# A change to a kernel

A Trainium2 kernel in raw Bass. Each change is traced through the code before it is run; then its result is given, and at the end why.

## The inputs

From the reference program:

~~~python
D_MODEL = 1024
BATCH = 1
SEQ = 2048
DEPTH = 1
DEC_BATCH = 1
DEC_SEQ = 32
PAST_LEN = 1024
CHUNK = 64
WINDOW = 128
WIN_CHUNKS = WINDOW // CHUNK
HEAD_DIM = 64
ATTN_WIDTH = D_MODEL // 2
N_HEADS = ATTN_WIDTH // HEAD_DIM
KV_HEADS = 2
GROUP = N_HEADS // KV_HEADS
KV_WIDTH = KV_HEADS * HEAD_DIM
LRU_WIDTH = D_MODEL // 2
LRU_HEADS = 8
LRU_BLOCK = LRU_WIDTH // LRU_HEADS
CONV_WIDTH = 4
RG_C = 8.0
MIX_WIDTH = ATTN_WIDTH + LRU_WIDTH
IN_COLS = ATTN_WIDTH + 2 * KV_WIDTH + 2 * LRU_WIDTH
D_FF = 4 * D_MODEL
EPS = 1e-6
NEG = -1e30
kernel_name = "hybrid_swa_sink_rglru_stream_step"
_drawn_inputs = setup_inputs
def setup_inputs(seed: int = 0) -> dict:
    key = jax.random.key(seed)
    ks = jax.random.split(key, 24)
    f = jnp.float32
    nrm = lambda k, s, sc: jax.random.normal(k, s, f) * sc
    a0 = jax.random.uniform(ks[13], (DEPTH, LRU_WIDTH), f, 0.9, 0.999)
    sa = a0 ** (1.0 / RG_C)
    lam = jnp.log(sa) - jnp.log1p(-sa)
    return {
        "x_prompt": nrm(ks[0], (BATCH, SEQ, D_MODEL), 1.0),
        "x_sample": nrm(ks[1], (DEC_BATCH, DEC_SEQ, D_MODEL), 1.0),
        "cache_k": nrm(ks[2], (DEPTH, DEC_BATCH, WINDOW, KV_HEADS, HEAD_DIM), 1.0),
        "cache_v": nrm(ks[3], (DEPTH, DEC_BATCH, WINDOW, KV_HEADS, HEAD_DIM), 1.0),
        "state_conv": nrm(ks[4], (DEPTH, DEC_BATCH, CONV_WIDTH - 1, LRU_WIDTH), 1.0),
        "state_lru": nrm(ks[5], (DEPTH, DEC_BATCH, LRU_WIDTH), 0.5),
        "norm_mix_g": 1.0 + nrm(ks[6], (DEPTH, D_MODEL), 0.02),
        "w_in": nrm(ks[7], (DEPTH, D_MODEL, IN_COLS), D_MODEL ** -0.5),
        "attn_sinks": nrm(ks[8], (DEPTH, N_HEADS), 0.5),
        "conv_w": nrm(ks[9], (DEPTH, CONV_WIDTH, LRU_WIDTH), CONV_WIDTH ** -0.5),
        "conv_b": nrm(ks[10], (DEPTH, LRU_WIDTH), 0.02),
        "gate_a_w": nrm(ks[11], (DEPTH, LRU_HEADS, LRU_BLOCK, LRU_BLOCK), LRU_BLOCK ** -0.5),
        "gate_a_b": nrm(ks[12], (DEPTH, LRU_WIDTH), 0.02),
        "gate_x_w": nrm(ks[14], (DEPTH, LRU_HEADS, LRU_BLOCK, LRU_BLOCK), LRU_BLOCK ** -0.5),
        "gate_x_b": nrm(ks[15], (DEPTH, LRU_WIDTH), 0.02),
        "lru_lambda": lam,
        "w_out": nrm(ks[16], (DEPTH, MIX_WIDTH, D_MODEL), MIX_WIDTH ** -0.5),
        "norm_ffn_g": 1.0 + nrm(ks[17], (DEPTH, D_MODEL), 0.02),
        "w_up": nrm(ks[18], (DEPTH, D_MODEL, D_FF), D_MODEL ** -0.5),
        "w_down": nrm(ks[19], (DEPTH, D_FF, D_MODEL), D_FF ** -0.5),
        "final_norm_g": 1.0 + nrm(ks[20], (D_MODEL,), 0.02),
    }
def setup_inputs(seed=0):
    import zlib
    import numpy as np
    out = dict(_drawn_inputs(seed))
    spreads = {}
    factors = {'norm_mix_g': 2.712,
     'attn_sinks': 64.0,
     'gate_a_b': 8.0,
     'gate_x_b': 8.0,
     'norm_ffn_g': 3.241,
     'final_norm_g': 8.796}
    for name, (base, spread) in spreads.items():
        noise = np.random.default_rng([zlib.crc32(name.encode()), seed]).standard_normal(out[name].shape)
        drawn = base * np.exp(spread * noise) if base else spread * noise
        out[name] = __import__('jax').numpy.asarray(drawn.astype(out[name].dtype))
    for name, factor in factors.items():
        out[name] = (out[name] * factor).astype(out[name].dtype)
    return out
~~~

## The kernel

This version passes the check below. Parts that the changes do not touch are left out, as marked.

~~~python
from contextlib import ExitStack
import numpy as np
import concourse.bass as bass
from concourse import mybir
F32 = mybir.dt.float32
F32R = mybir.dt.float32r
ALU = mybir.AluOpType
ACT = mybir.ActivationFunctionType
AX_X = mybir.AxisListType.X
P = 128
D = 1024
SEQ = 2048
SAMPLE = 32
TOKENS = SEQ + SAMPLE
# ... lines 15 to 17 left out
KT = D // P
FF = 4 * D
FT = FF // P
LT = 4
# ... lines 22 to 27 left out
B1 = 448
NB1 = 4
FIRST = SEQ - NB1 * B1
XR, XR0 = 112, 96
B2 = 416
NB2 = TOKENS // B2
YR = 104
Z1 = 14
U1 = Z1 + 8
USES = Z1 + 16
# ... lines 38 to 43 left out
V_GMIX, V_GFFN, V_CW, V_CB, V_BA, V_BX, V_LAM, V_SC, V_SL = 0, 8, 16, 32, 36, 40, 44, 48, 60
VROWS = 64
class Chain:
    def __init__(self, eng, sem):
        self.eng, self.sem, self.base, self.n = eng, sem, 0, 0
    def link(self, ins):
        ins.then_inc(self.sem, 1)
        self.n += 1
        self.eng.wait_ge(self.sem, self.base + self.n)
# ... lines 53 to 58 left out
class Block1:
    def __init__(self, b, last=False):
        self.b, self.last = b, last
        self.first = isinstance(b, int) and b == 0
        self.n = FIRST + SAMPLE if self.first else B1
        self.xr = XR0 if self.first else XR
        self.tiles = self.n // self.xr
        self.segs = [(0, 0, FIRST), (FIRST + 3, FIRST, SAMPLE)] if self.first else [(0, 0, B1)]
        if self.first:
            self.rounds = [(0, CHUNK, CHUNK, CHUNK)]
            self.rounds += [(CHUNK * c, CHUNK, CHUNK * c, WINDOW) for c in range(1, FIRST // CHUNK)]
            self.rounds += [(FIRST, SAMPLE, K_SAMPLE, CHUNK + SAMPLE)]
        else:
            self.rounds = [(CHUNK * c, CHUNK, CHUNK * c, WINDOW) for c in range(B1 // CHUNK)]
    def before(self, each, in_first=None):
        if self.first:
            return 0
        return (each if in_first is None else in_first) + (self.b - 1) * each
    def next(self):
        return None if self.last else Block1(self.b + 1)
def use_after(n):
    return n + 1 if n < Z1 else Z1 + 2 * (n - Z1 + 1)
def build_program(nc, x_prompt, x_sample, cache_k, cache_v, state_conv, state_lru, norm_mix_g, w_in, attn_sinks,
# ... lines 82 to 85 left out
    with ctx:
        h_dram = nc.dram_tensor("h_scratch", (P, KT, TOKENS), F32, kind="Internal").ap()
        def sb(name, shape, dt=F32):
            return ctx.enter_context(nc.sbuf_tensor(name, shape, dt))
        def sem(name):
            return ctx.enter_context(nc.semaphore(name))
        raw = sb("raw", [P, 2, 2 * D])
        w_hi = [sb(f"w_hi{s}", [P, D], F32R) for s in range(2)]
        w_lo = [sb(f"w_lo{s}", [P, D], F32R) for s in range(2)]
        ident = sb("ident", [P, P])
        ones = sb("ones", [P, P])
        vec = sb("vec", [P, VROWS])
        eps_t = sb("eps_t", [P, 1])
# ... lines 99 to 120 stand in the diff
        pT = sb1("pT", [P, 2, 4, P])
        sq = sb1("sq", [P, 2, B1])
        sumsq = sb1("sumsq", [P, B1])
        rstd = sb1("rstd", [P, B1])
        gate_w = sb1("gate_w", [P, 2, LT, P])
        sink8 = sb1("sink8", [P, 8])
        sink = sb1("sink", [P, 2, 4])
# ... lines 128 to 130 left out
        tiny = sb1("tiny", [P, 8, LT])
        vrows = sb1("vrows", [VROWS, P])
        cache_rows = sb1("cache_rows", [CHUNK, 2, P])
        state = sb1("state", [P, 32])
        state_rows = sb1("state_rows", [32, P])
        krow = sb1("krow", [P, 2, P])
        phase1.close()
# ... lines 138 to 156 stand in the diff
        banks = [ctx.enter_context(nc.psum_tensor(f"bank{b}", [P, 512], F32)) for b in (0, 1, 4, 5)]
        banks = banks[0:2] + [scores_a[:, 0, :], scores_a[:, 1, :]] + banks[2:4]
        aux = ctx.enter_context(nc.psum_tensor("aux", [P, 2, 512], F32))
# ... lines 160 to 164 left out
        xt_ready, xt_copied, x_sq, sum_done = sem("xt_ready"), sem("xt_copied"), sem("x_sq"), sem("sum_done")
        xg_hi_done, xg_lo_done = sem("xg_hi_done"), sem("xg_lo_done")
        sum_all, std_done, rstd_done = sem("sum_all"), sem("std_done"), sem("rstd_done")
        ready, freed = sem("ready"), sem("freed")
# ... lines 169 to 172 left out
        vwin_ready, vwin_copied = sem("vwin_ready"), sem("vwin_copied")
        scores_ready, bound_done, exp_done = sem("scores_ready"), sem("bound_done"), sem("exp_done")
# ... lines 175 to 177 left out
        h_stored = sem("h_stored")
        halo_done = sem("halo_done")
        cache_in, cache_t, cache_copied = sem("cache_in"), sem("cache_t"), sem("cache_copied")
        state_set, state_t, state_copied = sem("state_set"), sem("state_t"), sem("state_copied")
        small_out = sem("small_out")
        dve_chain, act_chain, pool_chain = sem("dve_chain"), sem("act_chain"), sem("pool_chain")
        hnext_in, hcur_in, gfin_in = sem("hnext_in"), sem("hcur_in"), sem("gfin_in")
        sum2_done, sum2_all, std2_done = sem("sum2_done"), sem("sum2_all"), sem("std2_done")
        hn_done, hn_hi_done, hn_lo_done = sem("hn_done"), sem("hn_hi_done"), sem("hn_lo_done")
# ... lines 187 to 211 left out
        def like_unit1(w, n):
            if n < 10:
                return w[:, :].rearrange("p (c n) -> p c n", c=KT)
            if n < Z1:
                return w[:, :].rearrange("p (c kv d) -> p c kv d", c=KT, kv=2)
            return w[:, :].rearrange("p (c n) -> p c n", c=4)
        def like_unit2(w):
            return w[:, :].rearrange("p (c n) -> p c n", c=KT)
        def scores_of(r, m):
            t = scores_a if r % 2 == 0 else aux
# ... lines 222 to 227 stand in the diff
            return t[:, 0:LT * n].rearrange("p (j n) -> p j n", j=LT)
        @block.sync
        def _(sp):
            def load_group1(g):
                s = g % 2
                if g < 5:
                    dst, cols = raw[:, s, :].rearrange("p (c n) -> p c n", c=KT), slice(UNIT_COLS[g], UNIT_COLS[g] + 256)
# ... lines 235 to 271 left out
            first = Block1(0)
# ... lines 273 to 291 left out
            for new, old in ((nk_sample, cache_k), (nv_sample, cache_v)):
                sp.dma_start(new[0, 0, 0:WINDOW - SAMPLE].rearrange("s h d -> s (h d)"),
                             old[0, 0, SAMPLE:WINDOW].rearrange("s h d -> s (h d)")).then_inc(small_out, 16)
            sp.wait_ge(xt_ready, 2)
            load_x(first, 2)
            def mix_block(blk):
                units, uses = blk.before(U1), blk.before(USES)
                nxt = blk.next()
                for q in range(12):
                    sp.wait_ge(w_lo_done, units + (2 * q + 2 if q < 10 else q + 11))
                    if q + 2 < 12:
                        load_group1(q + 2)
                    elif nxt:
# ... lines 305 to 310 stand in the diff
                    if nxt and q == 9:
                        for r in (2, 3):
                            sp.wait_ge(xt_ready, nxt.before(8, 6) + 2 * (r - 2) + 2)
                            load_x(nxt, r)
                for half in range(2):
                    d = slice(4 * half, 4 * half + 4)
                    sp.wait_ge(freed, 2 + uses + Z1 + 8 + 4 * half + 4)
                    if blk.first:
                        sp.dma_start(h_dram[:, d, 0:FIRST], hacc[:, d, 0:FIRST]).then_inc(h_stored, 16)
                        sp.dma_start(h_dram[:, d, SEQ:TOKENS], hacc[:, d, FIRST:FIRST + SAMPLE]).then_inc(h_stored, 16)
                    else:
                        sp.dma_start(h_dram[:, d, bass.ds(FIRST + (blk.b - 1) * B1, B1)], hacc[:, d, :])\
                          .then_inc(h_stored, 16)
            mix_block(first)
            sp.dma_start(nk_sample[0, 0, WINDOW - SAMPLE:WINDOW].rearrange("s h d -> s (h d)"),
                         krow[CHUNK:CHUNK + SAMPLE, 0, :]).then_inc(small_out, 16)
            sp.dma_start(nv_sample[0, 0, WINDOW - SAMPLE:WINDOW].rearrange("s h d -> s (h d)"),
                         vrow[CHUNK:CHUNK + SAMPLE, 4, :]).then_inc(small_out, 16)
            with sp.Fori(1, NB1) as b:
                mix_block(Block1(b))
            mix_block(Block1(NB1, last=True))
            sp.dma_start(nk_prompt[0, 0].rearrange("s h d -> s (h d)"), krow[:, 1, :]).then_inc(small_out, 16)
            sp.dma_start(nv_prompt[0, 0].rearrange("s h d -> s (h d)"), vrow[:, 6, :]).then_inc(small_out, 16)
            sp.wait_ge(state_copied, 1)
            for dst, at, rows in ((nconv_prompt[0, 0].rearrange("t n -> (t n)"), 0, 12),
                                  (nconv_sample[0, 0].rearrange("t n -> (t n)"), 12, 12),
                                  (nlru_prompt[0, 0], 24, 4), (nlru_sample[0, 0], 28, 4)):
# ... lines 338 to 344 stand in the diff
                sp.wait_ge(yout_done, 1 + b * 4 + r + 1)
                if last and r == 3:
                    rest = YR - SAMPLE
                    sp.dma_start(y_prompt[0, SEQ - rest:SEQ, :], yout[0:rest, :]).then_inc(y_stored, 16)
                    sp.dma_start(y_sample[0], yout[rest:YR, :]).then_inc(y_stored, 16)
                else:
                    sp.dma_start(y_prompt[0, bass.ds(b * B2 + r * YR, YR), :], yout[0:YR, :]).then_inc(y_stored, 16)
            def loads(b, lo, hi, more, flush=False, ahead=False):
                for q in range(lo, hi):
                    sp.wait_ge(w_lo_done, G1 + b * U2 + 2 * q + 2)
                    if q + 2 < 32 or more:
                        load_group2((q + 2) % 32)
# ... lines 357 to 365 stand in the diff
            with sp.Fori(0, NB2 - 2) as b:
                loads(b, 16, 32, True)
                loads(b + 1, 0, 16, True, flush=True, ahead=True)
            loads(NB2 - 2, 16, 32, True)
            loads(NB2 - 1, 0, 16, True, flush=True)
            loads(NB2 - 1, 16, 32, False)
            for r in range(4):
                store_y(NB2 - 1, r, last=True)
            sp.wait_ge(y_stored, 16 + 16 * (4 * NB2 + 1))
        @block.gpsimd
        def _(pool):
            nc.gpsimd.memset(gate_w[:, :, :, :], 0.0).then_inc(const_set, 1)
            nc.gpsimd.memset(ident[:, :], 0.0).then_inc(const_set, 1)
            nc.gpsimd.memset(ones[:, :], 1.0).then_inc(const_set, 1)
# ... lines 380 to 396 stand in the diff
                    pool.wait_ge(sig_done, blk.before(8) + 4 * h + 4)
                    nc.gpsimd.tensor_tensor(pair(ix, n, h), pair(ix, n, h), pair(xc, n, h), ALU.mult).then_inc(ix_done, 1)
                for h in range(2):
                    pool.wait_ge(ix_done, blk.before(2) + h + 1)
                    pool.wait_ge(drive, blk.before(2) + h + 1)
                    nc.gpsimd.tensor_tensor(pair(ix, n, h), pair(ix, n, h), pair(rt, n, h), ALU.mult).then_inc(scan_in, 1)
                for r, (_, qn, _, nk) in enumerate(blk.rounds):
                    pool.wait_ge(share_done, blk.before(7, 5) + r + 1)
# ... lines 405 to 411 stand in the diff
            with pool.Fori(1, NB1) as b:
# ... lines 413 to 419 stand in the diff
                        nc.gpsimd.tensor_tensor(sumsq2[:, :], hnext[:, 0, :], hnext[:, 0, :], ALU.mult).then_inc(pool_chain, 1)
# ... lines 421 to 431 stand in the diff
        def _(act):
            chain = Chain(act, act_chain)
            def split1(blk, n):
# ... lines 435 to 437 left out
                nc.scalar.activation(like_unit1(w_hi[n % 2], n % U1), raw_unit1(n % U1), ACT.Copy).then_inc(w_hi_done, 1)
            def split2(b, n):
# ... lines 440 to 442 left out
                nc.scalar.activation(like_unit2(w_hi[n % 2]), raw_unit2(n % U2), ACT.Copy).then_inc(w_hi_done, 1)
            def step1(blk, n):
                act.wait_ge(ready, blk.before(USES) + use_after(n))
# ... lines 446 to 456 left out
            def prepare_x(blk, cs):
                n = blk.n
                for c in cs:
                    if c == 0:
                        act.wait_ge(xt_copied, blk.before(8, 6) + 2 * blk.tiles)
                    if c >= 2:
                        act.wait_ge(sum_done, blk.before(7) + max(1, c - 2))
# ... lines 464 to 469 stand in the diff
                act.wait_ge(bound_done, blk.before(7, 5) + r + 1)
                if r >= 2:
                    act.wait_ge(pT_ready, blk.before(7, 5) + r - 1)
                for a in range(4):
                    nc.scalar.activation(prob[m, t, a, 0:nk], scores_of(r, m)[:, a, 0:nk], ACT.Exp, scale=SCALE,
                                         bias=soft[m, t, 1, a:a + 1], accum_out=soft[m, t, 2, a:a + 1])
                nc.scalar.activation(soft[m, t, 4, :], soft[m, t, 4, :], ACT.Exp).then_inc(exp_done, 1)
# ... lines 477 to 482 left out
            def attn_high(blk, r):
                q0, qn, _, _ = blk.rounds[r]
                act.wait_ge(o_ready, blk.before(7, 5) + r + 1)
                nc.scalar.activation(mix_hi[:, 0:4, q0:q0 + qn], banks[5][:, 0:4 * qn].rearrange("p (t n) -> p t n", t=4),
                                     ACT.Copy).then_inc(o_hi, 1)
            def mix_block(blk):
                n, rounds = blk.n, len(blk.rounds)
# ... lines 490 to 493 left out
                for u in range(Z1):
                    step1(blk, u)
                    if u < LT:
                        act.wait_ge(freed, 2 + blk.before(USES) + u + 1)
                        for a, o, m in blk.segs:
                            nc.scalar.activation(tiles(xc, n)[:, u, o:o + m], uT[:, u, a:a + m], ACT.Identity,
                                                 scale=vec[:, V_CW + u:V_CW + u + 1],
                                                 bias=vec[:, V_CB + u:V_CB + u + 1]).then_inc(tap0, 1)
                    if 2 <= u < 6:
                        j = u - 2
                        for g, (dst, at) in enumerate(((rt, V_BA), (ix, V_BX))):
                            act.wait_ge(gates_ready, blk.before(8) + 2 * j + g + 1)
                            nc.scalar.activation(tiles(dst, n)[:, j, :], aux[:, g, 0:n], ACT.Sigmoid,
                                                 bias=vec[:, at + j:at + j + 1]).then_inc(sig_done, 1)
                    if u in (6, 7):
                        act.wait_ge(sig_done, blk.before(8) + 4 * (u - 6) + 4)
                        for j in (2 * (u - 6), 2 * (u - 6) + 1):
                            nc.scalar.activation(tiles(av, n)[:, j, :], tiles(rt, n)[:, j, :], ACT.Exp,
                                                 scale=decay[:, 0, j:j + 1]).then_inc(act_chain, 1)
                            chain.n += 1
                    if u in (7, 8):
                        act.wait_ge(act_chain, chain.base + chain.n)
                        for j in (2 * (u - 7), 2 * (u - 7) + 1):
                            nc.scalar.activation(tiles(rt, n)[:, j, :], tiles(rt, n)[:, j, :], ACT.Tanh,
                                                 scale=decay[:, 1, j:j + 1]).then_inc(tanh_done, 1)
# ... lines 519 to 524 left out
                    if u == 11:
                        act.wait_ge(vwin_ready, blk.before(2) + 2)
                        if blk.first:
                            for r, (_, _, _, nk) in enumerate(blk.rounds):
                                nc.scalar.activation(vrow[0:nk, r, :], aux[0:nk, r // 4, (r % 4) * P:(r % 4 + 1) * P],
                                                     ACT.Copy).then_inc(vwin_copied, 1)
                            nc.scalar.activation(krow[0:CHUNK + SAMPLE, 0, :], aux[0:CHUNK + SAMPLE, 1, P:2 * P],
                                                 ACT.Copy).then_inc(vwin_copied, 1)
                        else:
                            act.wait_ge(small_out, 4 * 16)
                            nc.scalar.activation(vrow[:, 0:4, :], aux[:, 0, :].rearrange("p (r n) -> p r n", r=4),
                                                 ACT.Copy).then_inc(vwin_copied, 1)
                            nc.scalar.activation(vrow[:, 4:7, :], aux[:, 1, 0:3 * P].rearrange("p (r n) -> p r n", r=3),
                                                 ACT.Copy).then_inc(vwin_copied, 1)
                            if blk.last:
                                nc.scalar.activation(krow[:, 1, :], aux[:, 1, 3 * P:4 * P], ACT.Copy).then_inc(vwin_copied, 1)
                    if u == 12:
                        for h in range(2):
                            act.wait_ge(mixed, blk.before(2) + h + 1)
                            nc.scalar.activation(mix_hi[:, 4 + 2 * h:6 + 2 * h, 0:n], tiles(rt, n)[:, 2 * h:2 * h + 2, :],
                                                 ACT.Copy).then_inc(lru_hi, 1)
                exps(blk, 0)
                for r in range(rounds):
                    if r + 1 < rounds:
                        exps(blk, r + 1)
                    if r % 2 == 1:
                        step1(blk, Z1 + r // 2)
# ... lines 552 to 567 stand in the diff
                    copy_x(nxt, 1)
                    step1(blk, 18)
                    copy_x(nxt, 2)
# ... lines 571 to 577 left out
            first = Block1(0)
            act.wait_ge(vec_t, 1)
            nc.scalar.activation(vec[:, :], aux[:, 0, 0:VROWS], ACT.Copy).then_inc(vec_ready, 1)
            act.wait_ge(raw_in[0], 32)
            for n in range(2):
                nc.scalar.activation(like_unit1(w_hi[n], n), raw_unit1(n), ACT.Copy).then_inc(w_hi_done, 1)
# ... lines 584 to 588 left out
            nc.scalar.activation(kT[:, K_SAMPLE:K_SAMPLE + CHUNK], aux[:, 1, 0:CHUNK], ACT.Copy).then_inc(cache_copied, 1)
            nc.scalar.activation(vT[:, K_SAMPLE:K_SAMPLE + CHUNK], aux[:, 1, CHUNK:2 * CHUNK], ACT.Copy).then_inc(cache_copied, 1)
            act.wait_ge(setup_done, 1)
            nc.scalar.activation(tiny[:, 2, :], tiny[:, 1, :], ACT.Exp, scale=-1.0).then_inc(decay_e, 1)
            act.wait_ge(setup_done, 2)
            mix_block(first)
            with act.Fori(1, NB1) as b:
                chain.enter(b - 1, LT)
                mix_block(Block1(b))
            chain.leave(NB1 - 1)
            mix_block(Block1(NB1, last=True))
            def step2(b, n, more=True):
# ... lines 601 to 612 stand in the diff
                nc.scalar.activation(yout[0:YR, :], aux[0:YR, :, :], ACT.Square, accum_out=ystat[0:YR, 0:1]).then_inc(act_chain, 1)
                chain.n += 1
                act.wait_ge(act_chain, chain.base + chain.n)
                nc.scalar.activation(ystat[0:YR, 1:2], ystat[0:YR, 0:1], ACT.Sqrt, scale=1.0 / D, bias=eps_t[0:YR, 0:1])\
                  .then_inc(ystd_done, 1)
            def up(b, flush):
                for j in range(FT):
                    act.wait_ge(unit_done, b * U2 + j + 1)
                    if j >= 2:
                        act.wait_ge(hid_lo_done, 32 * b + j - 1)
                    nc.scalar.activation(act_t[:, j % 2, :], banks[j % 2][:, 0:B2], ACT.Relu).then_inc(relu_done, 1)
# ... lines 624 to 631 stand in the diff
                    if prepare and m == 4:
# ... lines 633 to 641 stand in the diff
                down(b, True)
                up(b + 1, True)
            chain.leave(NB2 - 1)
            down(NB2 - 1, False, more=False)
            for r in range(4):
                y_deviation(NB2 - 1, r)
        @block.vector
        def _(dve):
            chain = Chain(dve, dve_chain)
            link = chain.link
            def split1(blk, n):
                dve.wait_ge(w_hi_done, blk.before(U1) + n + 1)
                m = n % U1
                nc.vector.tensor_tensor(like_unit1(w_lo[n % 2], m), raw_unit1(m), like_unit1(w_hi[n % 2].bitcast(F32), m),
                                        ALU.subtract).then_inc(w_lo_done, 1)
            def split2(b, n):
                dve.wait_ge(w_hi_done, G1 + b * U2 + n + 1)
                nc.vector.tensor_tensor(like_unit2(w_lo[n % 2]), raw_unit2(n % U2), like_unit2(w_hi[n % 2].bitcast(F32)),
                                        ALU.subtract).then_inc(w_lo_done, 1)
# ... lines 661 to 672 left out
            def take_z(blk, u):
                n, uses = blk.n, blk.before(USES)
# ... lines 675 to 694 left out
                for k, (dst, o, m) in enumerate(parts):
# ... lines 696 to 698 left out
                    ins = nc.vector.tensor_tensor(dst, a, b, ALU.mult)
                    if k == len(parts) - 1:
                        ins.then_inc(freed, 1)
            def convolve(blk, j):
                n = blk.n
                dve.wait_ge(tap0, blk.before(4, 8) + len(blk.segs) * (j + 1))
                for t in range(1, TAPS):
                    for k, (a, o, m) in enumerate(blk.segs):
                        x = tiles(xc, n)[:, j, o:o + m]
                        ins = nc.vector.scalar_tensor_tensor(x, uT[:, j, a + t:a + t + m], vec[:, V_CW + 4 * t + j:V_CW + 4 * t + j + 1],
# ... lines 709 to 715 left out
            def bound(blk, r):
# ... lines 717 to 722 left out
                nc.vector.tensor_tensor(soft[m, s, 4, :], sk, soft[m, s, 1, :], ALU.add).then_inc(bound_done, 1)
            def share(blk, r):
                _, qn, _, _ = blk.rounds[r]
                s, m = r % 2, slice(0, 2 * qn)
                dve.wait_ge(exp_done, blk.before(7, 5) + r + 1)
                link(nc.vector.tensor_tensor(soft[m, s, 2, :], soft[m, s, 2, :], soft[m, s, 4, :], ALU.add))
                nc.vector.reciprocal(soft[m, s, 3, :], soft[m, s, 2, :]).then_inc(share_done, 1)
            def attn_low(blk, r):
                q0, qn, _, _ = blk.rounds[r]
                dve.wait_ge(o_hi, blk.before(7, 5) + r + 1)
                nc.vector.tensor_tensor(mix_lo[:, 0:4, q0:q0 + qn], banks[5][:, 0:4 * qn].rearrange("p (t n) -> p t n", t=4),
                                        mix_hi.bitcast(F32)[:, 0:4, q0:q0 + qn], ALU.subtract).then_inc(o_lo, 1)
            def take_out(blk, h):
                n, u, d = blk.n, Z1 + h, h % 8
                dve.wait_ge(ready, blk.before(USES) + u + 1)
                if h == 0 and not blk.first:
                    dve.wait_ge(h_stored, blk.before(32, 64))
                if h == 8:
# ... lines 741 to 746 stand in the diff
                end = FIRST if blk.first else B1
                dve.wait_ge(std_done, blk.before(1) + 1)
                link(nc.vector.reciprocal(rstd[:, 0:n], rstd[:, 0:n]))
                for u in range(Z1):
# ... lines 751 to 791 left out
                    if u == 12:
# ... lines 793 to 798 left out
                        if blk.last:
                            nc.vector.tensor_copy(state[:, 24:28], carry[:, :]).then_inc(state_set, 1)
                for h in range(2):
                    dve.wait_ge(lru_hi, blk.before(2) + h + 1)
                    nc.vector.tensor_tensor(mix_lo[:, 4 + 2 * h:6 + 2 * h, 0:n], tiles(rt, n)[:, 2 * h:2 * h + 2, :],
                                            mix_hi.bitcast(F32)[:, 4 + 2 * h:6 + 2 * h, 0:n], ALU.subtract).then_inc(lru_lo, 1)
# ... lines 805 to 814 left out
                link(nc.vector.tensor_copy(kT[:, 0:CHUNK], kT[:, end:end + CHUNK]))
                nc.vector.tensor_copy(vT[:, 0:CHUNK], vT[:, end:end + CHUNK]).then_inc(halo_done, 1)
                for h in range(rounds, 8):
                    take_out(blk, h)
                    if h % 2 == 1:
# ... lines 820 to 829 stand in the diff
            link(nc.vector.memset(uT[:, :, 0:3], 0.0))
            link(nc.vector.memset(soft[:, :, :, :], 0.0))
# ... lines 832 to 858 left out
            nc.vector.tensor_scalar(decay[:, 1, :], pos, 4.0, None, ALU.mult).then_inc(setup_done, 1)
            dve.wait_ge(setup_done, 2)
            first = Block1(0)
            split1(first, 0)
            split1(first, 1)
            low_x(first, range(KT))
            mix_block(first)
            with dve.Fori(1, NB1) as b:
                chain.enter(b - 1, CHAIN1)
# ... lines 868 to 883 stand in the diff
                nc.vector.scalar_tensor_tensor(yout[0:YR, :].rearrange("p (a n) -> p a n", a=2), aux[0:YR, :, :],
                                               ystat[0:YR, 2:3], gfin[0:YR, :].rearrange("p (a n) -> p a n", a=2),
                                               ALU.mult, ALU.mult).then_inc(yout_done, 1)
            def up(b, flush):
                for j in range(FT):
                    split2(b, j + 2)
                    dve.wait_ge(sq_done, 32 * b + j + 1)
                    nc.vector.tensor_copy(hid_hi[:, j, :], act_t[:, j % 2, :]).then_inc(hid_hi_done, 1)
# ... lines 892 to 899 stand in the diff
                    if m + 34 < U2 or more:
                        split2(b, m + 34)
                    if (m % 8) // 2 == 3:
                        d = 2 * (m // 8) + m % 2
                        dve.wait_ge(unit_done, b * U2 + 32 + m + 1)
                        nc.vector.tensor_tensor(hcur[:, d, :], banks[2 + (d // 2) % 2 * 2 + d % 2][:, 0:B2], hcur[:, d, :], ALU.add)\
                          .then_inc(y_done, 1)
                    if prepare and m == 4:
# ... lines 908 to 918 stand in the diff
                down(b, True)
                up(b + 1, True)
            chain.leave(NB2 - 1)
            down(NB2 - 1, False, more=False)
            for r in range(4):
                write_y(NB2 - 1, r)
        @block.tensor
        def _(pe):
# ... lines 927 to 976 left out
            def out_half(blk, h):
# ... lines 978 to 980 left out
                pe.wait_ge(freed, blk.before(USES) + u + 1)
                if h == 0:
                    pe.wait_ge(lru_lo, blk.before(2) + 2)
                if h == 8:
                    pe.wait_ge(o_lo, blk.before(7, 5) + len(blk.rounds))
# ... lines 986 to 991 stand in the diff
                nxt = blk.next()
                pe.wait_ge(sum_done, blk.before(7) + 7)
                nc.tensor.matmul(aux[:, 0, 0:n], ones[:, :], sumsq[:, 0:n], start=True, stop=True).then_inc(sum_all, 1)
                for u in range(Z1):
                    pe.wait_ge(w_lo_done, units + u + 1)
                    pe.wait_ge(freed, uses + u + 1)
# ... lines 998 to 1030 left out
                pe.wait_ge(freed, 2 + uses + Z1)
                pe.wait_ge(vwin_copied, 6 if blk.first else 6 + (blk.b - 1) * 2 + 2 + blk.last)
                scores(blk, 0)
                scores(blk, 1)
                for r in range(len(blk.rounds)):
# ... lines 1036 to 1039 left out
                    if r + 2 < len(blk.rounds):
                        scores(blk, r + 2)
                for h in range(len(blk.rounds), 8):
                    out_half(blk, h)
# ... lines 1044 to 1052 stand in the diff
                    transpose_x(nxt, 0)
                    transpose_x(nxt, 1)
                    out_half(blk, 8)
# ... lines 1056 to 1060 left out
            first = Block1(0)
            pe.wait_ge(const_set, 4)
            pe.wait_ge(const_in, 14 * 16)
            nc.tensor.transpose(aux[:, 0, 0:VROWS], vrows[:, :], ident[0:VROWS, 0:VROWS]).then_inc(vec_t, 1)
# ... lines 1065 to 1069 left out
            nc.tensor.transpose(aux[:, 1, 0:CHUNK], cache_rows[:, 0, :], ident[0:CHUNK, 0:CHUNK])
            nc.tensor.transpose(aux[:, 1, CHUNK:2 * CHUNK], cache_rows[:, 1, :], ident[0:CHUNK, 0:CHUNK]).then_inc(cache_t, 1)
            pe.wait_ge(cache_copied, 2)
            mix_block(first)
# ... lines 1074 to 1082 stand in the diff
                for c in range(KT):
                    last = nc.tensor.transpose(aux[0:YR, c // 4, (c % 4) * P:(c % 4 + 1) * P], hcur[:, c, r * YR:(r + 1) * YR],
                                               ident[:, :])
                last.then_inc(yT_ready, 1)
            def up(b, flush):
                for j in range(FT):
# ... lines 1089 to 1091 left out
                    if j == 0:
                        for c in range(KT):
                            pe.wait_ge(hn_lo_done, 8 * b + c + 1)
                            last = product(banks[0][:, 0:B2], 0, (P, 0), lambda k: hn_hi[:, k, :], lambda k: hn_lo[:, k, :],
                                           [(c, c)], start=c == 0, stop=c == KT - 1)
                    else:
# ... lines 1098 to 1108 stand in the diff
                    pe.wait_ge(w_lo_done, G1 + b * U2 + 32 + m + 1)
                    if dp == 0 and a == 0:
# ... lines 1111 to 1113 left out
                    product(banks[2 + dp % 2 * 2 + a][:, 0:B2], m % 2, (P, 0), lambda k: hid_hi[:, k, :],
                            lambda k: hid_lo[:, k, :], [(c, kq * KT + c) for c in range(KT)],
                            start=kq == 0, stop=kq == 3).then_inc(unit_done, 1)
# ... lines 1117 to 1123 stand in the diff
                up(b + 1, True)
            down(NB2 - 1, False)
            pe.wait_ge(y_done, 8 * NB2)
# ... lines 1127 to 1147 left out
~~~

## The check

Each version is built for the chip and then run in the instruction-level simulator with its race detector on. The run must end, and the outputs must be finite and agree with the reference within bounds. A version can fail by a data race, a semaphore race, a deadlock, NaN or inf, wrong values, a read of memory that it has not written, or a refusal by the build. The simulator fills memory that was never written with NaN and refuses most reads of bytes that still belong to an earlier tile.

## Change 1, to the kernel above

~~~diff
--- before.py
+++ after.py
@@ -99,22 +99,22 @@
         phase1 = ExitStack()
         def sb1(name, shape, dt=F32):
             return phase1.enter_context(nc.sbuf_tensor(name, shape, dt))
+        xg_hi = sb1("xg_hi", [P, KT, B1], F32R)
+        xg_lo = sb1("xg_lo", [P, KT, B1], F32R)
         xrow = sb1("xrow", [P, 2, D])
+        xc = sb1("xc", [P, LT * B1])
+        av = sb1("av", [P, LT * B1])
+        ix = sb1("ix", [P, LT * B1])
+        gT = sb1("gT", [P, LT * B1])
         xT = sb1("xT", [P, KT, B1])
         hacc = sb1("hacc", [P, KT, B1])
-        xg_hi = sb1("xg_hi", [P, KT, B1], F32R)
-        xg_lo = sb1("xg_lo", [P, KT, B1], F32R)
         mix_hi = sb1("mix_hi", [P, KT, B1], F32R)
         mix_lo = sb1("mix_lo", [P, KT, B1], F32R)
         uT = sb1("uT", [P, LT, B1 + 3])
-        gT = sb1("gT", [P, LT * B1])
         kT = sb1("kT", [P, CHUNK + B1])
         vT = sb1("vT", [P, CHUNK + B1])
         qT = sb1("qT", [P, 2, 2 * B1])
-        xc = sb1("xc", [P, LT * B1])
         rt = sb1("rt", [P, LT * B1])
-        ix = sb1("ix", [P, LT * B1])
-        av = sb1("av", [P, LT * B1])
         carry = sb1("carry", [P, LT])
         vrow = sb1("vrow", [P, 7, P])
         prob = sb1("prob", [P, 2, 4, WINDOW])
@@ -138,19 +138,19 @@
         phase2 = ExitStack()
         def sb2(name, shape, dt=F32):
             return phase2.enter_context(nc.sbuf_tensor(name, shape, dt))
+        hnext = sb2("hnext", [P, KT, B2])
+        hn_hi = sb2("hn_hi", [P, KT, B2], F32R)
+        hn_t = sb2("hn_t", [P, B2])
+        rstd2 = sb2("rstd2", [P, B2])
+        sq2 = sb2("sq2", [P, B2])
+        sumsq2 = sb2("sumsq2", [P, B2])
+        hn_lo = sb2("hn_lo", [P, KT, B2], F32R)
+        act_t = sb2("act_t", [P, 2, B2])
         hid_hi = sb2("hid_hi", [P, FT, B2], F32R)
         hid_lo = sb2("hid_lo", [P, FT, B2], F32R)
-        hn_hi = sb2("hn_hi", [P, KT, B2], F32R)
-        hn_lo = sb2("hn_lo", [P, KT, B2], F32R)
-        hnext = sb2("hnext", [P, KT, B2])
         hcur = sb2("hcur", [P, KT, B2])
         gfin = sb2("gfin", [P, D])
         yout = sb2("yout", [P, D])
-        act_t = sb2("act_t", [P, 2, B2])
-        hn_t = sb2("hn_t", [P, B2])
-        sq2 = sb2("sq2", [P, B2])
-        sumsq2 = sb2("sumsq2", [P, B2])
-        rstd2 = sb2("rstd2", [P, B2])
         ystat = sb2("ystat", [P, 4])
         phase2.close()
         scores_a = ctx.enter_context(nc.psum_tensor("scores_a", [P, 2, 512], F32))
@@ -222,6 +222,8 @@
             return t[m, :, :].rearrange("p kv (j n) -> p (kv j) n", j=2)
         def flat(t, n):
             return t[:, 0:LT * n]
+        mlp = Block1(NB1 + 1)
+        mlp.n = B2
         def pair(t, n, h):
             return t[:, 2 * h * n:2 * (h + 1) * n]
         def tiles(t, n):
@@ -305,6 +307,10 @@
                         load_group1(q - 10)
                     else:
                         load_group2(q - 10)
+                    if blk.last and q == 7:
+                        sp.wait_ge(freed, 2 + uses + Z1)
+                        sp.wait_ge(h_stored, blk.before(32, 64))
+                        sp.dma_start(hnext[:, :, :], h_dram[:, :, 0:B2]).then_inc(hnext_in, 16)
                     if nxt and q == 2:
                         load_x(nxt, 0)
                         load_x(nxt, 1)
@@ -338,7 +344,6 @@
                 sp.dma_start(dst.rearrange("(r p) -> r p", p=P), state_rows[at:at + rows, :]).then_inc(small_out, 16)
             sp.wait_ge(small_out, 10 * 16)
             sp.wait_ge(h_stored, 64 + 32 * NB1)
-            sp.dma_start(hnext[:, :, :], h_dram[:, :, 0:B2]).then_inc(hnext_in, 16)
             sp.dma_start(hcur[:, :, :], h_dram[:, :, 0:B2]).then_inc(hcur_in, 16)
             sp.dma_start(gfin[:, :], final_norm_g.rearrange("(a n) -> a n", a=1).to_broadcast([P, D])).then_inc(y_stored, 16)
             def store_y(b, r, last=False):
@@ -357,9 +362,9 @@
                     if ahead and q == 1:
                         sp.wait_ge(hn_done, 8 * b + 8)
                         sp.dma_start(hnext[:, :, :], h_dram[:, :, bass.ds((b + 1) * B2, B2)]).then_inc(hnext_in, 16)
-                    if flush and 2 <= q < 6:
-                        store_y(b - 1, q - 2)
-                    if flush and q == 7:
+                    if flush and q in (2, 4, 5, 7):
+                        store_y(b - 1, (2, 4, 5, 7).index(q))
+                    if flush and q == 8:
                         sp.wait_ge(yT_ready, 4 * b)
                         sp.dma_start(hcur[:, :, :], h_dram[:, :, bass.ds(b * B2, B2)]).then_inc(hcur_in, 16)
             loads(0, 0, 16, True, ahead=True)
@@ -380,17 +385,19 @@
             pool.wait_ge(const_set, 2)
             nc.gpsimd.affine_select(out=ident[:, :], in_=ident[:, :], compare_op=ALU.not_equal, fill=1.0, base=0,
                                     pattern=[[-1, P]], channel_multiplier=1).then_inc(const_set, 1)
+            def add_square(blk, c):
+                sums = blk.before(7)
+                pool.wait_ge(x_sq, blk.before(8) + c + 1)
+                if c == 1:
+                    nc.gpsimd.tensor_tensor(sumsq[:, 0:blk.n], sq[:, 0, 0:blk.n], sq[:, 1, 0:blk.n], ALU.add)\
+                      .then_inc(sum_done, 1)
+                else:
+                    pool.wait_ge(sum_done, sums + c - 1)
+                    nc.gpsimd.tensor_tensor(sumsq[:, 0:blk.n], sumsq[:, 0:blk.n], sq[:, c % 2, 0:blk.n], ALU.add)\
+                      .then_inc(sum_done, 1)
             def sum_squares(blk):
-                sums = blk.before(7)
                 for c in range(1, KT):
-                    pool.wait_ge(x_sq, blk.before(8) + c + 1)
-                    if c == 1:
-                        nc.gpsimd.tensor_tensor(sumsq[:, 0:blk.n], sq[:, 0, 0:blk.n], sq[:, 1, 0:blk.n], ALU.add)\
-                          .then_inc(sum_done, 1)
-                    else:
-                        pool.wait_ge(sum_done, sums + c - 1)
-                        nc.gpsimd.tensor_tensor(sumsq[:, 0:blk.n], sumsq[:, 0:blk.n], sq[:, c % 2, 0:blk.n], ALU.add)\
-                          .then_inc(sum_done, 1)
+                    add_square(blk, c)
             def mix_block(blk):
                 n = blk.n
                 for h in range(2):
@@ -405,7 +412,12 @@
                     m = slice(0, 2 * qn)
                     share = soft[m, r % 2, 3, :].rearrange("p (a o) -> p a o", o=1).to_broadcast([2 * qn, 4, nk])
                     nc.gpsimd.tensor_tensor(prob[m, r % 2, :, :nk], prob[m, r % 2, :, :nk], share, ALU.mult).then_inc(probs_done, 1)
-                if not blk.last:
+                    if blk.last and r >= 2:
+                        add_square(mlp, r - 1)
+                if blk.last:
+                    for c in range(len(blk.rounds) - 1, KT):
+                        add_square(mlp, c)
+                else:
                     sum_squares(blk.next())
             sum_squares(Block1(0))
             mix_block(Block1(0))
@@ -413,7 +425,7 @@
                 mix_block(Block1(b))
             mix_block(Block1(NB1, last=True))
             def sum_squares2(b):
-                chain = b * 8
+                chain = (b - 1) * 8
                 pool.wait_ge(hnext_in, 16 * b + 16)
                 for c in range(KT):
                     if c == 0:
@@ -421,11 +433,10 @@
                         pool.wait_ge(pool_chain, chain + 1)
                     else:
                         if c > 1:
-                            pool.wait_ge(sum2_done, b * 7 + c - 1)
+                            pool.wait_ge(sum2_done, (b - 1) * 7 + c - 1)
                         nc.gpsimd.tensor_tensor(sq2[:, :], hnext[:, c, :], hnext[:, c, :], ALU.mult).then_inc(pool_chain, 1)
                         pool.wait_ge(pool_chain, chain + c + 1)
                         nc.gpsimd.tensor_tensor(sumsq2[:, :], sumsq2[:, :], sq2[:, :], ALU.add).then_inc(sum2_done, 1)
-            sum_squares2(0)
             with pool.Fori(1, NB2) as b:
                 sum_squares2(b)
         @block.scalar
@@ -464,6 +475,18 @@
                     nc.scalar.activation(sq[:, c % 2, 0:n], xT[:, c, 0:n], ACT.Square).then_inc(x_sq, 1)
                     nc.scalar.activation(xg_hi[:, c, 0:n], xT[:, c, 0:n], ACT.Copy, scale=vec[:, V_GMIX + c:V_GMIX + c + 1])\
                       .then_inc(xg_hi_done, 1)
+            def square_h(c):
+                if c == 0:
+                    act.wait_ge(hnext_in, 16)
+                if c >= 2:
+                    act.wait_ge(sum_done, mlp.before(7) + max(1, c - 2))
+                nc.scalar.activation(sq[:, c % 2, 0:B2], hnext[:, c, :], ACT.Square).then_inc(x_sq, 1)
+            def deviation2(b):
+                act.wait_ge(sum2_all, b + 1)
+                nc.scalar.activation(rstd2[:, :], aux[:, 0, 0:B2], ACT.Sqrt, scale=1.0 / D, bias=eps_t[:, 0:1]).then_inc(std2_done, 1)
+            def hn_high(b, c):
+                act.wait_ge(hn_done, 8 * b + c + 1)
+                nc.scalar.activation(hn_hi[:, c, :], (hn_t, sq2)[c % 2][:, :], ACT.Copy).then_inc(hn_hi_done, 1)
             def exps(blk, r):
                 _, qn, _, nk = blk.rounds[r]
                 m, t = slice(0, 2 * qn), r % 2
@@ -552,16 +575,23 @@
                     if r:
                         attn_high(blk, r - 1)
                     copy_pT(blk, r)
+                    if blk.last and r:
+                        square_h(r - 1)
                 for h in range(rounds, 8):
                     if h % 2 == 1:
                         step1(blk, Z1 + h // 2)
                     if h == rounds:
                         attn_high(blk, rounds - 1)
                 if blk.last:
+                    for c in range(rounds - 1, KT):
+                        square_h(c)
                     act.wait_ge(state_t, 1)
-                    nc.scalar.activation(state_rows[:, :], aux[0:32, 0, 0:P], ACT.Copy).then_inc(state_copied, 1)
+                    nc.scalar.activation(state_rows[:, :], aux[0:32, 1, 0:P], ACT.Copy).then_inc(state_copied, 1)
+                    deviation2(0)
                     for h in range(4):
                         step1(blk, 18 + h)
+                        hn_high(0, 2 * h)
+                        hn_high(0, 2 * h + 1)
                 else:
                     act.wait_ge(freed, 2 + blk.before(USES) + Z1 + 8)
                     copy_x(nxt, 0)
@@ -601,12 +631,6 @@
                 act.wait_ge(unit_done, b * U2 + n + 1)
                 if n + 2 < U2 or more:
                     split2(b, n + 2)
-            def deviation2(b):
-                act.wait_ge(sum2_all, b + 1)
-                nc.scalar.activation(rstd2[:, :], aux[:, 0, 0:B2], ACT.Sqrt, scale=1.0 / D, bias=eps_t[:, 0:1]).then_inc(std2_done, 1)
-            def hn_high(b, c):
-                act.wait_ge(hn_done, 8 * b + c + 1)
-                nc.scalar.activation(hn_hi[:, c, :], hn_t[:, :], ACT.Copy).then_inc(hn_hi_done, 1)
             def y_deviation(b, r):
                 act.wait_ge(yT_ready, 4 * b + r + 1)
                 act.wait_ge(y_stored, 16 * (4 * b + r) + 16)
@@ -624,8 +648,8 @@
                     split2(b, j + 2)
                     act.wait_ge(relu_done, 32 * b + j + 1)
                     nc.scalar.activation(act_t[:, j % 2, :], act_t[:, j % 2, :], ACT.Square).then_inc(sq_done, 1)
-                    if flush and j in (2, 4, 6, 8):
-                        y_deviation(b - 1, j // 2 - 1)
+                    if flush and j in (2, 5, 8, 11):
+                        y_deviation(b - 1, j // 3)
             def down(b, prepare, more=True):
                 for m in range(32):
                     step2(b, 32 + m, more)
@@ -633,9 +657,7 @@
                         deviation2(b + 1)
                     if prepare and m >= 7 and (m - 7) % 3 == 0 and (m - 7) // 3 < KT:
                         hn_high(b + 1, (m - 7) // 3)
-            deviation2(0)
-            for c in range(KT):
-                hn_high(0, c)
+            act.wait_ge(h_stored, 64 + 32 * NB1)
             up(0, False)
             with act.Fori(0, NB2 - 1) as b:
                 chain.enter(b, 4)
@@ -741,6 +763,22 @@
                     dve.wait_ge(freed, 2 + blk.before(USES) + Z1 + 8)
                 other = xT if h < 8 else hacc
                 nc.vector.tensor_tensor(hacc[:, d, 0:n], banks[u % 2][:, 0:n], other[:, d, 0:n], ALU.add).then_inc(freed, 1)
+            def deviation2(b):
+                dve.wait_ge(std2_done, b + 1)
+                link(nc.vector.reciprocal(rstd2[:, :], rstd2[:, :]))
+            def low2(b, c):
+                dve.wait_ge(hn_hi_done, 8 * b + c + 1)
+                nc.vector.tensor_tensor(hn_lo[:, c, :], (hn_t, sq2)[c % 2][:, :], hn_hi.bitcast(F32)[:, c, :], ALU.subtract)\
+                  .then_inc(hn_lo_done, 1)
+            def normalise2(b, c):
+                if c >= 2:
+                    dve.wait_ge(hn_lo_done, 8 * b + c - 1)
+                nc.vector.scalar_tensor_tensor((hn_t, sq2)[c % 2][:, :], hnext[:, c, :], vec[:, V_GFFN + c:V_GFFN + c + 1],
+                                               rstd2[:, :], ALU.mult, ALU.mult).then_inc(hn_done, 1)
+                if c:
+                    low2(b, c - 1)
+                if c == KT - 1:
+                    low2(b, c)
             def mix_block(blk):
                 n, rounds = blk.n, len(blk.rounds)
                 nxt = blk.next()
@@ -820,10 +858,15 @@
                         next_split(blk, Z1 + h // 2)
                     if h == rounds:
                         attn_low(blk, rounds - 1)
+                if blk.last:
+                    deviation2(0)
                 for couple in range(4):
                     take_out(blk, 8 + 2 * couple)
                     take_out(blk, 9 + 2 * couple)
                     next_split(blk, 18 + couple)
+                    if blk.last:
+                        for c in (2 * couple, 2 * couple + 1):
+                            normalise2(0, c)
                     if nxt and couple >= 1:
                         low_x(nxt, range(3 * (couple - 1), min(3 * couple, KT)))
             nc.vector.memset(eps_t[:, :], EPS).then_inc(freed, 2)
@@ -868,16 +911,6 @@
                 mix_block(Block1(b))
             chain.leave(NB1 - 1)
             mix_block(Block1(NB1, last=True))
-            def deviation2(b):
-                dve.wait_ge(std2_done, b + 1)
-                link(nc.vector.reciprocal(rstd2[:, :], rstd2[:, :]))
-            def normalise2(b, c):
-                if c:
-                    dve.wait_ge(hn_lo_done, 8 * b + c)
-                nc.vector.scalar_tensor_tensor(hn_t[:, :], hnext[:, c, :], vec[:, V_GFFN + c:V_GFFN + c + 1], rstd2[:, :],
-                                               ALU.mult, ALU.mult).then_inc(hn_done, 1)
-                dve.wait_ge(hn_hi_done, 8 * b + c + 1)
-                nc.vector.tensor_tensor(hn_lo[:, c, :], hn_t[:, :], hn_hi.bitcast(F32)[:, c, :], ALU.subtract).then_inc(hn_lo_done, 1)
             def write_y(b, r):
                 dve.wait_ge(ystd_done, 4 * b + r + 1)
                 link(nc.vector.reciprocal(ystat[0:YR, 2:3], ystat[0:YR, 1:2]))
@@ -892,8 +925,8 @@
                     dve.wait_ge(hid_hi_done, 32 * b + j + 1)
                     nc.vector.tensor_tensor(hid_lo[:, j, :], act_t[:, j % 2, :], hid_hi.bitcast(F32)[:, j, :], ALU.subtract)\
                       .then_inc(hid_lo_done, 1)
-                    if flush and j in (2, 4, 6, 8):
-                        write_y(b - 1, j // 2 - 1)
+                    if flush and j in (2, 5, 8, 11):
+                        write_y(b - 1, j // 3)
             def down(b, prepare, more=True):
                 dve.wait_ge(hcur_in, 16 * b + 16)
                 for m in range(32):
@@ -908,11 +941,9 @@
                         deviation2(b + 1)
                     if prepare and m >= 7 and (m - 7) % 3 == 0 and (m - 7) // 3 < KT:
                         normalise2(b + 1, (m - 7) // 3)
-            dve.wait_ge(hnext_in, 16)
+            dve.wait_ge(h_stored, 64 + 32 * NB1)
+            dve.wait_ge(small_out, 10 * 16)
             nc.vector.memset(ystat[:, :], 0.0).then_inc(yout_done, 1)
-            deviation2(0)
-            for c in range(KT):
-                normalise2(0, c)
             up(0, False)
             with dve.Fori(0, NB2 - 1) as b:
                 chain.enter(b, 5)
@@ -986,6 +1017,14 @@
                 k0 = 4 if h < 8 else 0
                 product(banks[u % 2][:, 0:n], unit % 2, (256, (h % 2) * P), lambda k: mix_hi[:, k, 0:n],
                         lambda k: mix_lo[:, k, 0:n], [(k, k0 + k) for k in range(4)]).then_inc(ready, 1)
+            def sum_all2(b):
+                first = isinstance(b, int) and b == 0
+                if first:
+                    pe.wait_ge(sum_done, mlp.before(7) + 7)
+                else:
+                    pe.wait_ge(sum2_done, 7 * b)
+                nc.tensor.matmul(aux[:, 0, 0:B2], ones[:, :], sumsq[:, 0:B2] if first else sumsq2[:, :],
+                                 start=True, stop=True).then_inc(sum2_all, 1)
             def mix_block(blk):
                 n = blk.n
                 uses, units = blk.before(USES), blk.before(U1)
@@ -1044,9 +1083,10 @@
                     if h == len(blk.rounds):
                         attend(blk, h - 1)
                 if blk.last:
+                    pe.wait_ge(exp_done, blk.before(7, 5) + len(blk.rounds))
                     pe.wait_ge(state_set, 1)
-                    pe.wait_ge(vwin_copied, 6 + NB1 * 2 + 1)
-                    nc.tensor.transpose(aux[0:32, 0, 0:P], state[:, :], ident[:, :]).then_inc(state_t, 1)
+                    nc.tensor.transpose(aux[0:32, 1, 0:P], state[:, :], ident[:, :]).then_inc(state_t, 1)
+                    sum_all2(0)
                     for h in range(8, 16):
                         out_half(blk, h)
                 else:
@@ -1074,9 +1114,6 @@
             with pe.Fori(1, NB1) as b:
                 mix_block(Block1(b))
             mix_block(Block1(NB1, last=True))
-            def sum_all2(b):
-                pe.wait_ge(sum2_done, 7 * b + 7)
-                nc.tensor.matmul(aux[:, 0, 0:B2], ones[:, :], sumsq2[:, :], start=True, stop=True).then_inc(sum2_all, 1)
             def transpose_y(b, r):
                 if r:
                     pe.wait_ge(yout_done, 1 + 4 * b + r)
@@ -1098,11 +1135,11 @@
                         last = product(banks[j % 2][:, 0:B2], j % 2, (P, 0), lambda k: hn_hi[:, k, :], lambda k: hn_lo[:, k, :],
                                        [(c, c) for c in range(KT)])
                     last.then_inc(unit_done, 1)
-                    if flush and j in (1, 3, 5, 7):
+                    if flush and j in (1, 4, 7, 10):
                         if j == 1:
                             pe.wait_ge(y_done, 8 * b)
                             pe.wait_ge(std2_done, b + 1)
-                        transpose_y(b - 1, j // 2)
+                        transpose_y(b - 1, j // 3)
             def down(b, prepare):
                 for m in range(32):
                     dp, kq, a = m // 8, (m % 8) // 2, m % 2
@@ -1117,7 +1154,7 @@
                     if prepare and m == 3:
                         pe.wait_ge(yout_done, 1 + 4 * b)
                         sum_all2(b + 1)
-            sum_all2(0)
+            pe.wait_ge(freed, 2 + (NB1 + 1) * USES)
             up(0, False)
             with pe.Fori(0, NB2 - 1) as b:
                 down(b, True)
~~~

### Trace

1. The diff, in order:
   - Phase-1 and phase-2 SBUF lists are reordered.
   - `mlp = Block1(NB1 + 1)`, with `n` = 416, is added.
   - SP loads `hnext` inside the last block at q == 7. The late load goes. `store_y` moves to q in (2,4,5,7) and the `hcur` load to q == 8.
   - Pool gets `add_square`, used with `mlp` in the last block. `sum_squares2` starts at b = 1 with shifted counts.
   - ACT adds `square_h` and moves `deviation2` and `hn_high` into the last block. State rows are copied from aux bank 1. y deviations go to j in (2,5,8,11).
   - DVE moves `deviation2` and a two-buffer `normalise2` into the last block, and adds `h_stored` and `small_out` waits.
   - PE puts the state transpose in aux bank 1, calls `sum_all2(0)` early, and adds a `freed` wait. y transposes go to j in (1,4,7,10).

2. Layout in floats per partition. Phase 1: xg_hi 0–3584, xg_lo –7168, xrow –9216, xc –11008, av –12800, ix –14592, gT –16384, xT –19968, hacc –23552, mix_hi –27136, mix_lo –30720, then uT, kT, vT, qT, rt to about 37132, carry, vrow, prob to about 39056, and pT, sq, sumsq, rstd, gate_w after. Phase 2: hnext 0–3328, hn_hi –6656, hn_t –7072, rstd2 –7488, sq2 –7904, sumsq2 –8320, hn_lo –11648, act_t –12480, hid_hi –25792, hid_lo –39104, hcur –42432, gfin –43456, yout –44480. Sizes are only permuted, so the total does not grow.

3. Does the early `hnext` load hit live xg_hi? SP waits `freed, 2 + uses + Z1`, so all 14 z units are taken and PE has finished reading xg_hi. `h_stored, blk.before(32, 64)` = 64 + 3·32 = 160 covers every store of blocks 0 to 3. Columns 0:416 lie in block 0 (256 columns) and block 1. No last-block store has been issued yet, so 160 is a full count.

4. Can SP block there? At q = 7 it has passed `w_lo_done` units + 16 and loaded group 9 (units 18 and 19). The z units need groups 0 to 6. No cycle.

5. `mlp.before(7)` = 7 + 4·7 = 35 and `before(8)` = 40, matching five blocks of 7 and 8. Last-block rounds number 7. Pool r = 2..6 gives c = 1..5, then `range(6, 8)` gives 6 and 7: seven increments, ending at 42. PE waits for 42.

6. Do ACT and Pool lock up? ACT runs `square_h(r-1)` after `copy_pT(r)`. Pool at r = 2 multiplies first, then waits x_sq 42, which ACT gives at r = 2. ACT at r = 3 waits sum_done 36, from Pool r = 2. ACT at r = 5 waits 37, from Pool r = 3, which needs x_sq 43 from ACT r = 3. `square_h(7)` waits 40, from Pool r = 6, which needs `square_h(5)`. Every edge points back. Slot reuse also holds: c = 4 overwrites sq slot 0 after add 2. The earlier sum over `sumsq` was read before the deviation that ACT had already awaited.

7. aux: odd rounds score into both banks. PE now waits exp_done 5 + 21 + 7 = 33, so all exps have been read, and bounds precede them. The removed `vwin_copied` wait asked for 6 + 8 + 1 = 15; PE earlier in the block waits 6 + 6 + 2 + 1 = 15. The state transpose uses bank 1 and the sum bank 0, so ACT reading one while PE writes the other is not the same-bank collision the Trainium skill's PSUM page warns of.

8. Chain in the tail: PE `sum_all2(0)` → ACT `deviation2(0)` → DVE reciprocal. DVE has issued `attn_low(6)` and `take_out(7)` before its wait; ACT has issued `attn_high(6)` and `step1(17)` before the last squares. PE out halves 8 and 9 follow. ACT step1(18) then waits ready 120 + 24 and precedes `hn_high(0,0)`. Nothing circles.

9. `normalise2`: c = 0 writes hn_t, c = 1 writes sq2 and then `low2(0)` waits hn_hi_done 1. c = 2 waits hn_lo_done 1 before overwriting hn_t, c = 3 waits 2 before sq2; c = 7 drains `low2(6)` and `low2(7)`. Early writes: hn_hi and hn_t cover finished xg, rstd2 and sq2 cover xg_lo and xrow whose transposes are copied, and hn_lo covers xc and av. Pool's xc reads precede `scan_in`, which feeds the scan; the exact scan lines are left out.

10. sq2 is now shared between DVE/ACT and Pool. `hn_done` 8 fires before `low2(0,7)` reads sq2, and SP's next `hnext` load waits hn_done 8. Could Pool at b = 1 then write sq2 too soon? That load sits at q == 1, behind `w_lo_done` G1 + 4. Unit 3's low part is issued by DVE at `up` j = 1, after `low2(0,7)`; the Trainium skill's PSUM page calls the VectorE queue strict FIFO. `low2(0,7)` itself waited for ACT's read. For later b the load also waits for unit 3 of the new block, after m = 28 of the previous `down`. In reverse, DVE writes sq2 only after std2_done, which follows Pool's last add. Ordered both ways.

11. Pool counts: b = 1 starts pool_chain at 0 and sum2_done at 0; PE waits 7·b, met by Pool b. `isinstance(b, int)` selects sumsq only for the literal 0.

12. Phase-2 start: DVE waits h_stored 64 + 128 = 192 and small_out 160 (2 + 2 + 2 + 4 DMAs) before writing hid_hi over hacc and hid_lo over vrow. hcur goes over sq and sumsq after SP's same waits; PE's sum matmul precedes out half 8, so the final stores imply it finished. yout waits y_stored, behind gfin. Up's banks 0 and 1 are guarded by freed 2 + 5·30 = 152.

13. Flush spacing: transposes at PE j = 1,4,7,10 give r = 0..3; writes at 2,5,8,11 give j // 3 = 0..3. SP at q = 2 needs unit 5 (DVE j = 3), after write 0. At q = 4, unit 9 (j = 7), before ACT's j = 8, which needs store 1. At q = 5, unit 11 (j = 9), before j = 11. At q = 7, unit 15 (j = 13), after write 3. At q = 8, hcur loads after all four transposes. No wait points forward. Chain totals stay 5 links per trip on DVE and 4 on ACT; the first reciprocal only moves earlier in the same queue.

14. The riskiest new access is Pool's write of the shared sq2 after `low2(b,7)`; SP's `w_lo_done` wait at q == 1 closes it. Bank use of the left-out transposes is not visible but unchanged. The forecast is that the check is met.

Verdict before the run: it passes the check (chance of passing: 85 in 100).

### Result

The version passed the check.

## Why change 1 passed

A near version failed with a data race:

~~~text
PsumBankConflict: PSUM bank conflict (core 0): DVE READ(bank0) and the earlier PE WRITE(bank0) both use PSUM bank 2, partitions 0-31, and nothing orders them: the earlier instruction is PE instruction #3208 and engine DVE is only synchronized with PE instructions through #3195.
Prior Instruction I-7548 :  PE Matmult wait:S[hn_lo_done]>=1 out=[dt.float32@bank0_set:[[512, 128], [1, 416]]] in=[dt.float32r@hn_hi_set:[[3328, 128], [1, 416]], dt.float32r@w_hi0_set:[[1024, 128], [1, 128]]] start_tensor_calc=True stop_tensor_calc=False tile_size=(128, 128) tile_position=(0, 0) 
[cut]
~~~

From that version to this one:

~~~diff
--- before.py
+++ after.py
@@ -1155,4 +1155,5 @@
                         pe.wait_ge(yout_done, 1 + 4 * b)
                         sum_all2(b + 1)
+            pe.wait_ge(freed, 2 + (NB1 + 1) * USES)
             up(0, False)
             with pe.Fori(0, NB2 - 1) as b:
~~~

The near version breaks at the entry to `up(0, False)` on PE. The change moves `normalise2(0, c)` between the couples of the last block, so `low2` raises `hn_lo_done` to 1 after `take_out(8)` and `take_out(9)`, while DVE still has `take_out` 10 to 15 to run. The first matmul of `up` writes `banks[0]` and waits `hn_lo_done` for 1, which no longer implies that those reads are over.

PE's last `out_half`, h = 15, has u = 29 and waits `freed` 120 + 30 = 150. That covers `take_out(13)` only. `take_out(14)` reads `banks[0]` and `take_out(15)` reads `banks[1]`, both still open. `pe.wait_ge(freed, 2 + (NB1 + 1) * USES)` asks for 152, the count after both.

The near version lacks that one line. Its message shows the Matmult with `S[hn_lo_done]>=1` writing bank0 against a DVE read, with DVE synchronized with PE only through #3195, short of #3208. The DVE instruction is not named; it is likely `take_out(14)`. The rule is the message's: the two accesses to one bank must be ordered. The PSUM page agrees, as a PE write and a VectorE read of one bank and quadrant at once collide. Before the change, `normalise2` followed every `take_out`, so `hn_lo_done` sufficed.

On a chip. No chip run of this version is shown, and a pass in the simulator leaves that open.

The trace in hindsight. The forecast was right. Step 12 decided it: "Up's banks 0 and 1 are guarded by freed 2 + 5·30 = 152" names the exact line and count, though in one sentence and without saying that `hn_lo_done` alone had become too early. Step 14 ranked the shared `sq2` as riskiest; its closing by the q == 1 wait recounts correctly, and no run isolates it. Step 9 rested on left-out scan lines and step 14 on left-out transposes; the pass settles both for the simulator only.

To carry over. When work that raises a semaphore is moved ahead of a phase's last PSUM reads, check whether a later matmul relied on that semaphore to know the bank was free, and count the freeing semaphore up to the last reader.
